# A change to a kernel

A Trainium2 kernel in raw Bass. Each change is traced through the code before it is run; then its result is given, and at the end why.

## The inputs

From the reference program:

~~~python
D_MODEL = 1024
BATCH = 1
SEQ = 512
DEPTH = 1
CHUNK = 64
HEAD_DIM = 64
SB_HEADS = 8
FOX_HEADS = 8
SB_WIDTH = SB_HEADS * HEAD_DIM
FOX_WIDTH = FOX_HEADS * HEAD_DIM
MIX_WIDTH = SB_WIDTH + FOX_WIDTH
FFN_HIDDEN = 2816
Q_BLOCK = 128
N_SUBLAYERS = 3
EPS = 1e-6
IN_COLS = 3 * SB_WIDTH + 4 * FOX_WIDTH + FOX_HEADS
kernel_name = 'hybrid_stickbreak_forgetting_macaron_block'
_drawn_inputs = setup_inputs
def setup_inputs(seed: int = 0) -> dict:
    key = jax.random.key(seed)
    ks = jax.random.split(key, 24)
    f32 = jnp.float32
    def nrm(k, shape, s):
        return jax.random.normal(k, shape, f32) * s
    def gain(k, shape):
        return 1.0 + 0.05 * jax.random.normal(k, shape, f32)
    d = D_MODEL
    return {
        'x': jax.random.normal(ks[0], (BATCH, SEQ, d), f32),
        'c': jax.random.normal(ks[1], (BATCH, d), f32),
        'w_ada': nrm(ks[2], (DEPTH, d, 3 * N_SUBLAYERS * d), 0.5 * d ** -0.5),
        'b_ada': nrm(ks[3], (DEPTH, 3 * N_SUBLAYERS * d), 0.02),
        'g_ffn1': gain(ks[4], (DEPTH, d)),
        'w_ffn1_up': nrm(ks[5], (DEPTH, d, 2 * FFN_HIDDEN), d ** -0.5),
        'w_ffn1_down': nrm(ks[6], (DEPTH, FFN_HIDDEN, d), FFN_HIDDEN ** -0.5),
        'g_mix': gain(ks[7], (DEPTH, d)),
        'w_in': nrm(ks[8], (DEPTH, d, IN_COLS), d ** -0.5),
        'b_forget': 2.0 + 0.5 * jax.random.normal(ks[9], (DEPTH, FOX_HEADS), f32),
        'g_fox_q': gain(ks[10], (DEPTH, HEAD_DIM)),
        'g_fox_k': gain(ks[11], (DEPTH, HEAD_DIM)),
        'g_sb_out': gain(ks[12], (DEPTH, SB_WIDTH)),
        'g_fox_out': gain(ks[13], (DEPTH, FOX_WIDTH)),
        'w_out': nrm(ks[14], (DEPTH, MIX_WIDTH, d), MIX_WIDTH ** -0.5),
        'g_ffn2': gain(ks[15], (DEPTH, d)),
        'w_ffn2_up': nrm(ks[16], (DEPTH, d, 2 * FFN_HIDDEN), d ** -0.5),
        'w_ffn2_down': nrm(ks[17], (DEPTH, FFN_HIDDEN, d), FFN_HIDDEN ** -0.5),
        'g_final': gain(ks[18], (d,)),
    }
def setup_inputs(seed=0):
    import zlib
    import numpy as np
    out = dict(_drawn_inputs(seed))
    spreads = {}
    factors = {'g_ffn1': 7.599,
     'g_mix': 3.992,
     'g_fox_q': 8.0,
     'g_fox_k': 8.0,
     'g_sb_out': 27.889,
     'g_fox_out': 42.478,
     'g_ffn2': 7.903}
    for name, (base, spread) in spreads.items():
        noise = np.random.default_rng([zlib.crc32(name.encode()), seed]).standard_normal(out[name].shape)
        drawn = base * np.exp(spread * noise) if base else spread * noise
        out[name] = __import__('jax').numpy.asarray(drawn.astype(out[name].dtype))
    for name, factor in factors.items():
        out[name] = (out[name] * factor).astype(out[name].dtype)
    return out
~~~

## The kernel

This version passes the check below. Parts that the changes do not touch are left out, as marked.

~~~python
from contextlib import ExitStack
import concourse.bass as bass
from concourse import mybir
ALU = mybir.AluOpType
ACT = mybir.ActivationFunctionType
F32 = mybir.dt.float32
F32R = mybir.dt.float32r
BF16 = mybir.dt.bfloat16
AX_X = mybir.AxisListType.X
EXP_LN_SET = "natural_log_exp_and_others"
P = 128
SEQ = 512
TB = SEQ // P
D = 1024
KC = D // P
FFN = 2816
FC = FFN // P
# ... lines 18 to 20 left out
EPS = 1e-6
# ... lines 22 to 27 left out
P1, P5, P2, P6, P7, P4, P3 = range(7)
# ... lines 29 to 55 left out
HALF = SEQ // 2
# ... lines 57 to 59 left out
DOWN_PIECES = tuple((name, *source, half, add) for name, first, second in (
    (S1, (0, 1), (1, 1)), (S2, (0, 0), (S1, None)), (S3, (0, 0), (0, 1)), (S4, (1, 0), (S2, None)))
    for add, source in enumerate((first, second)) for half in range(2))
# ... lines 63 to 139 left out
        c, part, half = queue[0]
# ... lines 141 to 191 left out
        before = units[p - 1] if p else None
# ... lines 193 to 255 left out
):
    ctx = ExitStack()
    with ctx:
# ... lines 259 to 295 left out
        small = keep("small", [P, 32])
# ... lines 297 to 309 left out
        ada_w = at("ada_w", [P, 2, D], F32, region + 2 * FC * SEQ * 4)
        ada_acc = at("ada_acc", [P, D], F32, region + 2 * FC * SEQ * 4 + 2 * D * 4)
        xr_nat = at("xr_nat", [P, TB, D], F32, region)
        x_nat = at("x_nat", [P, TB, D], F32, region + TB * D * 4)
        xr = at("xr", [P, KC, SEQ], F32, region + TB * D * 4)
        scale_line = at("scale_line", [P, 2, SEQ], F32, region + 2 * FC * SEQ * 4 + 3 * D * 4)
        vecs = at("vecs", [P, P], F32, region + 109056)
        ada_first = at("ada_first", [P, 4, KC, SEQ], F32, region + 2 * TB * D * 4)
        w2_hi = at("w2_hi", [P, SPLIT, WS], F32R, region)
        w2_lo = at("w2_lo", [P, SPLIT, WS], F32R, region + SPLIT * WS * 4)
        KB = 1024
# ... lines 321 to 347 left out
        y = at("y", [P, TB, D], F32, h_offset + 16 * KB)
        gfin_row = at("gfin_row", [P, D], F32, region + 22 * KB + 5632)
# ... lines 350 to 356 left out
        v_hi = keep("v_hi", [P, 2, 2 * TB, 3, HD], F32R)
        v_lo = keep("v_lo", [P, 2, 2 * TB, 3, HD], F32R)
# ... lines 359 to 386 left out
        assert region + 2 * FC * SEQ * 4 + 3 * D * 4 <= beyond + 3 * SEQ * 4
        w_sums = nc.dram_tensor("w_sums", (4 * SEQ, (FC - SEVEN0) * P), F32).ap()
        d_sums = nc.dram_tensor("d_sums", (4, K_HALF * P, SEQ), F32).ap()
        bank = [ctx.enter_context(nc.psum_tensor(f"bank{i}", [P, SEQ], F32)) for i in range(8)]
# ... lines 391 to 401 left out
        x_in = [sem(f"x_in{tb}") for tb in range(TB)]
        w_in_sem = [sem(f"w_loaded{i}") for i in range(RAW)]
        ada_in = [sem("ada_loaded0"), sem("ada_loaded1")]
        gfin_in = sem("gfin_in")
# ... lines 406 to 409 left out
        x_turned = sem("x_turned")
        x_upd, sq_done, sq_added = sem("x_upd"), sem("sq_done"), sem("sq_added")
# ... lines 412 to 414 left out
        silu_done, hid_f32, hid_hi_done, hid_done = (
            sem("silu_done"), sem("hid_f32"), sem("hid_hi_done"), sem("hid_done"))
# ... lines 417 to 440 left out
        t_sum, out_kept = sem("t_sum"), sem("out_kept")
        y_first, ms_half = sem("y_first"), sem("ms_half")
# ... lines 443 to 449 left out
        ssq_done, ms_done, fln_done, frstd_done, y_done, stored = (
            sem("ssq_done"), sem("ms_done"), sem("fln_done"), sem("frstd_done"), sem("y_done"), sem("stored"))
# ... lines 452 to 487 left out
        def k_made(j):
            if j >= SBJ:
                return nrm_hi, norm_of("k", j) + 1
            ci = [c for c, chunk in enumerate(CHUNKS) if chunk[0:2] == ("k", j)][0]
            until = STEPS.index(("evac", ci))
            return chunk_hi, 1 + sum({"v": 2, "q": 1, "k": 1, "g": 0}[CHUNKS[step[1]][0]]
                                     for step in STEPS[:until] if step[0] == "evac")
        def z_read(unit):
            return (d_ready, unit + 1) if unit < 5 * SBJ else (max_done, unit - 5 * SBJ + 1)
        def side(h):
            return slice(h * HALF, (h + 1) * HALF)
        def uses(f, q):
            return T_UP2 + 4 * (f - 1) + (2, 1, 3, 4)[q]
        def parts(f, n):
            return 3 * (f - SEVEN0) + n
        def half_of(buf, n, width=HALF):
            return buf[:, n * width:(n + 1) * width]
        kept_g1, kept_g2 = half_of(tmp_a[:, 0, :], 0), half_of(tmp_a[:, 0, :], 1)
        kept_c12, kept_c21 = half_of(tmp_a[:, 1, :], 0), half_of(tmp_a[:, 1, :], 1)
        def bank_of(f, what):
            return {"first": (0, 1), "sixth": (6, 3), "fifth": (7, 2)}[what][f % 2]
        def sum_of(f, what):
            return half_of(bank[bank_of(f, what)], 0)
        hid11, hid12, hid21, hid22 = (hid[:, k * K_HALF:(k + 1) * K_HALF, n * HALF:(n + 1) * HALF]
                              for k in range(2) for n in range(2))
        moving = {P1: hid11, P5: hid11, P2: hid21, P6: hid11, P7: hid12, P4: hid21, P3: hid22}
        t_made = {P5: 3, P6: 6, P7: 9, P4: 12}
        bank_set = {P1: (4, 5), P2: (4, 5), P5: (0, 7), P3: (0, 7), P6: (6, 1), P7: (6, 1), P4: (6, 1)}
# ... lines 516 to 522 stand in the diff
            return 3 * KC + sum(len(parts) for _, parts, _ in SETS[:s]) + (s > 2)
        def last_added(n):
            return added(len(SETS)) + n
        def chunk_done(i, n):
# ... lines 527 to 533 stand in the diff
                n += step[0] in ("stat", "decay")
                if step == until:
                    return n
        block = ctx.enter_context(nc.Block())
        @block.gpsimd
        def _(pool):
            g = nc.gpsimd
            made = [0]
            def link(ins):
                made[0] += 1
                ins.then_inc(consts, 1)
                pool.wait_ge(consts, made[0])
            def select(buf, compare, fill, base, width):
                link(g.affine_select(out=buf[:], in_=buf[:], compare_op=compare, fill=fill, base=base,
                                     pattern=[[-1, width]], channel_multiplier=1))
            for buf in (ident, ident_bf):
                link(g.memset(buf[:], 0.0))
                select(buf, ALU.not_equal, 1.0, 0, P)
            assert made[0] == N_IDENT
            for buf in (mask_strict, mask_causal, pair_mean, rowsel_f):
                link(g.memset(buf[:], 0.0))
            link(g.memset(ones[:], 1.0))
            select(mask_strict, ALU.is_gt, NEG, 0, P)
            select(mask_causal, ALU.is_ge, NEG, 0, P)
            for h in range(2):
                link(g.memset(pair_mean[h * HD:(h + 1) * HD, h * HD:(h + 1) * HD], 1.0 / HD))
            for base in (0, -32):
                select(rowsel_f, ALU.not_equal, 1.0, base, JOBS)
# ... lines 562 to 571 left out
            gate_a, gate_b = w_rows[0:SEQ, c0:FFN], w_rows[SEQ:D, c0:FFN]
            up_a, up_b = w_rows[0:SEQ, FFN + c0:2 * FFN], w_rows[SEQ:D, FFN + c0:2 * FFN]
# ... lines 574 to 579 left out
            def one_piece(dst, src, add):
# ... lines 581 to 584 left out
                if add:
                    ins = g.dma_start(dst, src, accum_op=ALU.add, max_dma_last_dim=2 * width)
# ... lines 587 to 605 left out
            def down_piece(name, k_half, c_half, half, add):
# ... lines 607 to 614 left out
                if add:
                    ins = g.dma_start(dst, src, accum_op=ALU.add, max_dma_last_dim=2048)
# ... lines 617 to 662 left out
        def _(sp):
            def load_w(t, slot, dst, src):
                sp.wait_ge(w_lo_done, t - RAW + 1)
                sp.dma_start(dst, src).then_inc(w_in_sem[slot], 16)
# ... lines 667 to 670 left out
            def load_up_first(n):
                c0 = n // 2 * P + n % 2 * FFN
                sp.dma_start(tile8(w_raw, n), up_v[0][:, :, c0:c0 + P]).then_inc(w_in_sem[n], 16)
            def load_ada(block, k):
                sp.wait_ge(ada_mul, KC * block + k - 1)
                sp.dma_start(ada_w[:, k % 2, :], ada_v[:, k, bass.ds(block * D, D)]).then_inc(ada_in[k % 2], 16)
            def load_pair(p, n):
                c0 = (p < 2) * D + p % 2 * SEQ
                sp.dma_start(ada_first[:, p, 2 * n:2 * n + 2, :], ada_v[:, 2 * n:2 * n + 2, c0:c0 + SEQ])\
# ... lines 680 to 683 left out
            for tb in range(TB):
                sp.dma_start(x_nat[:, tb, :], x[0, tb * P:(tb + 1) * P, :]).then_inc(x_in[tb], 16)
# ... lines 686 to 695 left out
            sp.dma_start(b_f[:], b_forget.rearrange("o h -> h o")).then_inc(fbias_in, 16)
            sp.dma_start(wf_raw[:], in_v[:, :, 7 * 512:7 * 512 + JOBS]).then_inc(wf_in, 16)
            sp.wait_ge(ada_mul, 2 * KC)
            with sp.Fori(0, UP_BLOCKS) as i:
# ... lines 700 to 704 left out
            with sp.Fori(0, 2) as i:
# ... lines 706 to 721 left out
            with sp.Fori(0, KC // RAW) as i:
# ... lines 723 to 727 left out
            def load_seven(f, q):
                n = f - SEVEN0
                if n == 0:
                    sp.wait_ge(w_used, T_UP2)
                elif n == 1:
                    sp.wait_ge(w_lo_done, T_UP2 + RAW)
                elif n == 2:
                    sp.wait_ge(w_used, T_UP2 + 4)
                else:
                    sp.wait_ge(w_used, uses(f - 3, q))
                if n == 0 and q == 1:
                    sp.wait_ge(sums_made, 16 * (N_PIECES + N_BEFORE))
# ... lines 740 to 745 left out
                sp.dma_start(up_raw[n % 3][q][:].rearrange("p (k n) -> p k n", n=P), src).then_inc(up_in[n % 3][q], 16)
            for f in range(SEVEN0, FC):
                for q in range(4):
                    load_seven(f, q)
            def load_down(t):
                i, n = divmod(t, 4)
                if t < 2:
                    sp.wait_ge(w_used, uses(FC - 3, 3))
                elif t < 4:
                    sp.wait_ge(w_used, uses(FC - 1, (0, 2)[t - 2]))
                elif t < D_RAW:
                    sp.wait_ge(w_used, T_DOWN2)
                    sp.wait_ge(hid_f32, 2 * FC)
                else:
                    sp.wait_ge(w_used, T_DOWN2 + t - D_RAW + 1)
                if i in (P1, P2, P4):
                    k_half, c_half = {P1: (0, 0), P2: (1, 0), P4: (1, 1)}[i]
                    k = k_half * K_HALF
                    src = down_v[1][:, k:k + K_HALF, c_half * SEQ + n * P:c_half * SEQ + (n + 1) * P]
                else:
                    name = {P5: S1, P6: S2, P7: S3, P3: S4}[i]
                    if n == 0:
                        sp.wait_ge(sums_made, 16 * (N_PIECES + {S1: 4, S2: 8, S3: 12, S4: 16}[name]))
                    src = d_sums[name].rearrange("(k p) n -> p k n", p=P)[:, :, n * P:(n + 1) * P]
                sp.dma_start(d_raw[t % D_RAW][:], src).then_inc(down_in[t % D_RAW], 16)
            for t in range(N_DOWN):
                load_down(t)
                if t == D_RAW:
                    sp.wait_ge(w_used, T_DOWN2)
# ... lines 775 to 781 stand in the diff
                sp.wait_ge(y_done, tb + 1)
                sp.dma_start(out[0, tb * P:(tb + 1) * P, 0:512], y[:, tb, 0:512]).then_inc(stored, 16)
            sp.wait_ge(stored, 16 * 6)
        @block.tensor
        def _(pe):
            mm = nc.tensor.matmul
            def three(dst, wh, wl, xh, xl, start, stop, skip=False):
                mm(dst, wh, xh, start=start, stop=False, skip_group_check=skip)
                mm(dst, wh, xl, start=False, stop=False, skip_group_check=skip)
                return mm(dst, wl, xh, start=False, stop=stop, skip_group_check=skip)
            def split_ready(t):
                pe.wait_ge(w_lo_done, t + 1)
            def scale_row(p, k):
                if k % 2 == 0:
                    pe.wait_ge(piece_in[p][k // 2], 16)
                last = mm(bank[4 + p][:], cond[:, k:k + 1].broadcast_to([P, P]), ada_first[:, p, k, :],
                          start=k == 0, stop=k == KC - 1)
                if k == KC - 1:
                    last.then_inc(row_up, 1)
            def scale_rest_row():
                pe.wait_ge(scale_rest, KC - ON_PE[SCALE_A])
                mm(bank[4 + SCALE_A][:], ones[:, 0:1].broadcast_to([P, P]), ada_acc[:, SEQ:2 * SEQ],
                   start=False, stop=True).then_inc(row_up, 1)
            def scale_columns(p):
                pe.wait_ge(row_kept, p + 1)
                for j in range(4):
                    last = mm(bank[7 - 3 * p][:, j:j + 1], scale_line[0:1, p, j * P:(j + 1) * P], ones[0:1, :],
# ... lines 809 to 827 left out
            def turn_x(k):
                if k >= 4:
                    pe.wait_ge(x_upd, k - 3)
                for tb in range(TB):
# ... lines 832 to 835 left out
                    if k == 0 and tb < TB - 1:
                        warm(3)
                last.then_inc(x_turned, 1)
            def turn_xr(k):
                if 3 <= k < KC - 1:
                    pe.wait_ge(x_upd, k + 2)
                elif k == KC - 1:
                    pe.wait_ge(xr_ready, 4)
                for tb in range(TB):
# ... lines 845 to 905 left out
            def up_pair(base, f, j, hid0):
                for half in range(2):
                    split_ready(base + 2 * f + half)
                    if half == 0:
                        pe.wait_ge(hid_f32, hid0 + f - 1)
# ... lines 911 to 928 left out
            for n in range(KC - 1):
                pe.wait_ge(x_upd, n + KC - 1)
# ... lines 931 to 940 left out
            pe.wait_ge(x_upd, n + KC - 1)
# ... lines 942 to 997 left out
            for step in STEPS:
                kind = step[0]
                if kind == "proj":
# ... lines 1001 to 1013 left out
                    if what == "v":
                        part = t - first_tile
                        for kk in range(2 * half, 2 * half + 2):
                            k = 4 * part + kk
                            for tb in range(TB):
# ... lines 1019 to 1084 left out
                elif kind == "values":
# ... lines 1086 to 1094 left out
                    for kb in range(TB):
                        q0 = min(kb, 2)
                        blocks = slice(3 * kb + q0, 3 * kb + TB)
                        vh, vl = (v[:, slot, 2 * kb + pl, h:h + 2, :] for v in (v_hi, v_lo))
                        ph, pl_ = (p[:, h, blocks, :] for p in (pt_hi, pt_lo))
                        last = three(bank[6][:, q0 * P:], vh, vl, ph, pl_, h == 0 and kb == 0,
                                     h == 1 and kb == TB - 1)
# ... lines 1102 to 1121 left out
            for n in range(4, KC - 1):
                pe.wait_ge(x_upd, 2 * KC + (n - 4 if n < 6 else n - 2) + 1)
# ... lines 1124 to 1129 left out
            pe.wait_ge(x_upd, 2 * KC + n - 1)
# ... lines 1131 to 1170 left out
            for f in range(SEVEN0, FC):
# ... lines 1172 to 1183 left out
                elif n == 1:
                    pe.wait_ge(hid_f32, FC + 2)
                else:
                    pe.wait_ge(c21_done, n - 1)
                product(sixth, f, 1, 0, *c_t2, True).then_inc(part_done, 1)
                if n == 0:
                    pe.wait_ge(combo_done, 2)
                elif n >= 2:
                    pe.wait_ge(c12_done, n - 1)
                product(fifth, f, 1, 1, *c_t1, True).then_inc(w_used, 1)
                pe.wait_ge(p1_done, n + 1)
                product(first, f, 0, 1, *b21, False).then_inc(w_used, 1)
                split_ready(t + 2)
                if n == 0:
                    pe.wait_ge(combo_done, 3)
                pe.wait_ge(u_done, n + 1)
                product(sixth, f, 2, 0, *c_t3, False).then_inc(part_done, 1)
                pe.wait_ge(p5_done, n + 1)
                product(fifth, f, 2, 1, *b22, False).then_inc(w_used, 1)
                split_ready(t + 3)
                if n == 0:
                    pe.wait_ge(combo_done, 4)
                pe.wait_ge(c22_part, n + 1)
                product(sixth, f, 3, 0, *c_t4, False).then_inc(w_used, 1)
            def down_chunk(i, n):
                dst = product_bank(i, n)
                opens = i in (P1, P5, P6) and n % 2 == 0 or (i, n) == (P3, 3)
                if i in (P2, P7, P4, P3):
                    pe.wait_ge(out_kept, evacuated({P2: 1, P7: 4, P4: 5, P3: 2}[i], (n | 1) + 1))
# ... lines 1213 to 1219 stand in the diff
                    if n == 0 and k in (0, 4, 8):
                        pe.wait_ge(hid_done, FC + 3 * i + k // 4 + 1)
                    last = three(dst, d_hi[t % D_HI][:, k, :], d_lo[t % D_RAW][:, k, :], x_hi[i % 2][:, k, :],
                                 x_lo[i % 2][:, k, :], opens and k == 0, k == K_HALF - 1, skip=True)
                    if (i, n, k) == (P3, 3, 5):
                        pe.wait_ge(x_upd, last_added(3))
                        for tb in range(2, TB):
                            turn_out(tb, 0, range(2, 3))
                last.then_inc(w_used, 1)
            def turn_out(tb, half, chunks):
                for b in chunks:
                    last = nc.tensor.transpose(turn_place(tb, half)[:, b * P:(b + 1) * P],
                                               xT[:, 4 * half + b, tb * P:(tb + 1) * P], ident[:])
                last.then_inc(x_turned, 1)
            for i in (P1, P5, P2, P6):
                for n in range(4):
                    down_chunk(i, n)
            pe.wait_ge(x_upd, added(4))
            for tb in range(2):
                turn_out(tb, 0, range(4))
            for i in (P7, P4):
# ... lines 1241 to 1252 stand in the diff
            down_chunk(P3, 3)
            pe.wait_ge(x_upd, last_added(4))
            pe.wait_ge(ssq_done, 8)
            for tb in range(2, TB):
                turn_out(tb, 0, range(3, 4))
        @block.scalar
        def _(act):
            a = nc.scalar.activation
            def split_hi(t, slot=None, raw=None, used=None):
                s = t % SPLIT if slot is None else slot
                r = t % RAW if raw is None else raw
                act.wait_ge(w_in_sem[r], landed(t, r))
                if used is not None:
                    act.wait_ge(w_used, used + 1)
                else:
                    act.wait_ge(w_used, t - SPLIT + 1)
                a(w_hi[:, s, :], w_raw[:, r, :], ACT.Copy).then_inc(w_hi_done, 1)
            def down_high(t):
                act.wait_ge(down_in[t % D_RAW], 16 * (t // D_RAW + (2 if t % D_RAW < 4 else 1)))
                if t in (1, 2):
                    act.wait_ge(w_used, uses(FC - 1, 2 * t - 2))
                elif t in (3, 4):
                    act.wait_ge(w_used, T_DOWN2)
                    act.wait_ge(hid_f32, 2 * FC)
                elif t >= D_HI:
                    act.wait_ge(w_used, T_DOWN2 + t - D_HI + 1)
                a(d_hi[t % D_HI][:], d_raw[t % D_RAW][:], ACT.Copy).then_inc(w_hi_done, 1)
            def keep_out(s, n):
# ... lines 1281 to 1283 left out
                if s >= 2:
                    act.wait_ge(x_upd, added(s - 1))
                a(out_part[s % 2][:, n, :], product_bank(i, n), ACT.Copy,
                  scale=(gate if sign > 0 else amp)[:, k0 + n:k0 + n + 1]).then_inc(out_kept, 1)
                if (s, n) == (2, 3):
                    a(last_fifth[:], product_bank(i, n), ACT.Copy, scale=amp[:, n:n + 1]).then_inc(out_kept, 1)
            def moving_high(i, j):
                k0, k1 = K_GROUPS[j]
                if i == P1:
                    act.wait_ge(hid_f32, FC + k1)
# ... lines 1294 to 1301 left out
                a(x_hi[i % 2][:, k0:k1, :], moving[i][:, k0:k1, :], ACT.Copy, scale=-1.0 if i == P3 else 1.0)\
# ... lines 1303 to 1311 left out
            def square_nat(tb):
                act.wait_ge(x_in[tb], 16)
                a((tmp_a if tb % 2 == 0 else tmp_b)[:].rearrange("p b n -> p (b n)"), x_nat[:, tb, :], ACT.Square,
                  accum_out=small[:, 16 + tb:17 + tb]).then_inc(nat_sq, 1)
            def keep_x(k):
                act.wait_ge(x_turned, k + 1)
                a(xT[:, k, :], bank[k % 4][:], ACT.Copy).then_inc(x_upd, 1)
            for tb in range(TB):
# ... lines 1320 to 1322 left out
            act.wait_ge(nat_sq, TB)
            a(small[:, 20:24], small[:, 16:20], ACT.Ln, bias=EPS, scale=1.0 / D).then_inc(nat_ln, 1)
            act.wait_ge(nat_ln, 1)
            a(small[:, 20:24], small[:, 20:24], ACT.Exp, scale=-0.5).then_inc(nat_rstd, 1)
# ... lines 1327 to 1363 left out
            def silu_left(f):
                act.wait_ge(w_used, uses(f, 0))
                act.wait_ge(hid_f32, FC + f)
# ... lines 1367 to 1373 left out
            def keep_xr(k):
                act.wait_ge(xr_turned, k + 1)
                if k == 0:
                    act.wait_ge(x_turned, KC)
# ... lines 1378 to 1409 left out
            def hidden_high(f, j, hid0):
                act.wait_ge(hid_f32, hid0 + f + 1)
# ... lines 1412 to 1433 left out
            for n in range(KC - 1):
                for part in range(3):
                    t = T_DOWN1 + 3 * n + part
                    if part == 2:
                        act.wait_ge(x_upd, n + KC + 1)
# ... lines 1439 to 1448 left out
            def side_square(s, h):
                act.wait_ge(*((x_left, s), (x_upd, (s + 1) * KC))[h])
                act.wait_ge(sq_added, (KC + 1) * (s - 1) + KC)
                a(tmp_a[:, 1, side(h)], xT[:, KC - 1, side(h)], ACT.Square).then_inc((sq_left, sq_done)[h], 1)
            def side_rstd(s, h, b):
                act.wait_ge((sum_left, sum_done)[h], s)
                a(rstd[:, side(h)], bank[b][:, 0:HALF], ACT.Ln, bias=EPS, scale=1.0 / D).then_inc((ln_left, ln_done)[h], 1)
# ... lines 1456 to 1484 left out
            for step in STEPS:
# ... lines 1486 to 1548 left out
                elif kind == "stat":
# ... lines 1550 to 1554 left out
                    a(rstd[:], bank[7][:], ACT.Ln, bias=EPS).then_inc(stat_read, 1)
# ... lines 1556 to 1594 left out
                elif kind == "prep":
# ... lines 1596 to 1600 left out
                    for s, (h, i, c0) in enumerate(UNITS[u]):
                        seg = buf[:, c0:c0 + (i + 1) * P]
                        last = a(seg, seg, ACT.Exp, bias=small[:, 4 * (unit % 2) + s:4 * (unit % 2) + s + 1],
                                 accum_out=small[:, 8 + 4 * (unit % 2) + s:9 + 4 * (unit % 2) + s])
# ... lines 1605 to 1618 left out
            for n in range(KC - 1):
# ... lines 1620 to 1623 left out
                act.wait_ge(x_upd, n + 2 * KC + 1)
# ... lines 1625 to 1683 left out
            nc.scalar.preload_act_table_set(EXP_LN_SET)
            down_high(2)
            act.wait_ge(gacc_done, 4)
            def square_out(tb, half, c0, c1, column):
                src = turn_place(tb, half)[:, c0:c1]
                a(y[:, tb, 512 * half + c0:512 * half + c1], src, ACT.Square, accum_out=small[:, column + tb:column + tb + 1])\
                    .then_inc(ssq_done, 1)
            def out_rstd(tb, column, ready):
                act.wait_ge(ms_done, ready)
                a(small[:, 28 + tb:29 + tb], small[:, column + tb:column + tb + 1], ACT.Ln, bias=small[:, 24 + tb:25 + tb],
                  scale=1.0 / D).then_inc(fln_done, 1)
                act.wait_ge(fln_done, tb + 1)
                a(small[:, 28 + tb:29 + tb], small[:, 28 + tb:29 + tb], ACT.Exp, scale=-0.5).then_inc(frstd_done, 1)
            for i in (P1, P5, P2, P6, P7, P4, P3):
                for n in range(4):
                    if i < P3:
                        for j in HIGH_STEPS[n]:
                            moving_high(i + 1, j)
                    if n % 2 == 0 and (i or n):
                        done = i if n else i - 1
                        for m in range(2):
                            for part, entry in enumerate(SETS):
                                if entry[0] == done:
                                    keep_out(part, 2 - n + m)
                    if 4 * i + n + LEAD < N_DOWN:
                        down_high(4 * i + n + LEAD)
                if i == P7:
# ... lines 1711 to 1727 stand in the diff
                square_out(tb, 0, 0, 384, 8)
            for tb in range(2, TB):
                act.wait_ge(x_turned, KC + tb + 9)
                square_out(tb, 0, 384, 512, 20)
            for tb in range(2, TB):
                act.wait_ge(ssq_done, tb + 7)
# ... lines 1734 to 1740 stand in the diff
        @block.vector
        def _(dve):
            v = nc.vector
            def split_lo(t, slot=None, raw=None):
                s = t % SPLIT if slot is None else slot
                r = t % RAW if raw is None else raw
                dve.wait_ge(w_hi_done, t + 1)
                v.tensor_tensor(w_lo[:, s, :], w_raw[:, r, :], w_hi[:, s, :].bitcast(F32), ALU.subtract)\
                    .then_inc(w_lo_done, 1)
            def down_low(t):
                dve.wait_ge(w_hi_done, T_DOWN2 + t + 1)
                v.tensor_tensor(d_lo[t % D_RAW][:], d_raw[t % D_RAW][:], d_hi[t % D_HI][:].bitcast(F32), ALU.subtract)\
                    .then_inc(w_lo_done, 1)
            def moving_sum(i, j):
                k0, k1 = K_GROUPS[j]
                rows = slice(k0, k1)
                if i == P5:
                    dve.wait_ge(hid_f32, FC + K_HALF)
                    dve.wait_ge(hid_done, FC + 1 + j)
                    ins = v.tensor_tensor(hid11[:, rows, :], hid12[:, rows, :], hid11[:, rows, :], ALU.subtract)
                elif i == P6:
                    dve.wait_ge(hid_f32, 2 * FC)
                    dve.wait_ge(hid_done, FC + 6)
                    ins = v.tensor_tensor(hid11[:, rows, :], hid22[:, rows, :], hid11[:, rows, :], ALU.subtract)
                elif i == P4:
                    dve.wait_ge(hid_done, FC + 9)
                    dve.wait_ge(t_sum, 4 + j)
# ... lines 1768 to 1772 left out
            def moving_low(i, j):
# ... lines 1774 to 1777 left out
                if i == P3:
# ... lines 1779 to 1782 left out
            def add_out(s, m):
                where = SETS[s][1][m]
                k0, h = x_part[where]
                dve.wait_ge(out_kept, evacuated(s, 4))
                dve.wait_ge(x_upd, added(s) + m)
                v.tensor_tensor(xT[:, k0:k0 + 4, side(h)], xT[:, k0:k0 + 4, side(h)], out_part[s % 2], ALU.add)\
                    .then_inc(x_upd, 1)
                if s == 2:
                    dve.wait_ge(out_kept, evacuated(3, 0))
                    v.tensor_tensor(xT[:, 3, side(1)], xT[:, 3, side(1)], last_fifth[:], ALU.add).then_inc(x_upd, 1)
            def last_update(n):
                dve.wait_ge(w_used, chunk_done(P3, n))
                dve.wait_ge(x_upd, last_added(n))
                v.scalar_tensor_tensor(xT[:, n, side(1)], product_bank(P3, n), amp[:, n:n + 1], xT[:, n, side(1)],
                                       ALU.mult, ALU.add).then_inc(x_upd, 1)
            v.memset(vecs[:], 0.0).then_inc(vec_zero, 1)
            v.memset(wf[:].bitcast(F32), 0.0).then_inc(wf_zero, 1)
            def ada_product(k, source, products):
                if k == 0:
                    ins = v.tensor_scalar(ada_acc[:], source, cond[:, 0:1], None, ALU.mult)
                else:
                    dve.wait_ge(ada_mul, products)
                    ins = v.scalar_tensor_tensor(ada_acc[:], source, cond[:, k:k + 1], ada_acc[:], ALU.mult, ALU.add)
                ins.then_inc(ada_mul, 1)
            def piece_product(p, k):
# ... lines 1808 to 1812 left out
                else:
                    dve.wait_ge(ada_mul, KC * (p - 2) + k)
                    ins = v.scalar_tensor_tensor(ada_acc[:, c0:c0 + SEQ], ada_first[:, p, k, :], cond[:, k:k + 1],
                                                 ada_acc[:, c0:c0 + SEQ], ALU.mult, ALU.add)
                ins.then_inc(ada_mul, 1)
            def scale_rest_product(k):
# ... lines 1819 to 1822 left out
                else:
# ... lines 1824 to 1826 left out
                    ins = v.scalar_tensor_tensor(acc, ada_first[:, SCALE_A, k, :], cond[:, k:k + 1], acc, ALU.mult, ALU.add)
                ins.then_inc(scale_rest, 1)
            def piece_sum(order, c0, b):
                dve.wait_ge(ada_col, order)
                v.tensor_tensor(ada[:, c0:c0 + 4], bank[b][:, 0:4], vcol[:, c0:c0 + 4], ALU.add).then_inc(ada_out, 1)
            def first_amp(half):
                dve.wait_ge(ada_out, half + 2)
                v.scalar_tensor_tensor(amp[:, 4 * half:4 * half + 4], ada[:, KC + 4 * half:KC + 4 * half + 4], 1.0,
                                       vcol[:, R_G[0] + 4 * half:R_G[0] + 4 * half + 4], ALU.add, ALU.mult)\
# ... lines 1836 to 1839 left out
            def ada_sum(block, columns):
                dve.wait_ge(ada_col, columns)
                for half in range(2):
                    v.tensor_reduce(small[:, 16 + 4 * half:20 + 4 * half],
                                           bank[4 + half][:].rearrange("p (j n) -> p j n", n=P), AX_X, ALU.add).then_inc(ada_red, 1)
                dve.wait_ge(ada_red, 2 * columns - 8)
                v.tensor_tensor(ada[:, bass.ds(KC * block, KC)], small[:, 16:24], vcol[:, bass.ds(KC * block, KC)], ALU.add)\
                    .then_inc(ada_out, 1)
            def coefficients(s):
                dve.wait_ge(ada_out, 3 * s + 4)
                v.scalar_tensor_tensor(amp[:], ada[:, (3 * s + 1) * KC:(3 * s + 2) * KC], 1.0, col(R_G[s], KC),
                                       ALU.add, ALU.mult).then_inc(coef, 1)
# ... lines 1852 to 1875 left out
            def sixth_plus_first(f):
                dve.wait_ge(part_done, parts(f, 2))
                dve.wait_ge(p1_done, f - SEVEN0 + 1)
                v.tensor_tensor(kept_u, sum_of(f, "sixth"), kept_p1[f % 2], ALU.add).then_inc(u_done, 1)
            def right_up(f):
                n = f - SEVEN0
                dve.wait_ge(part_done, parts(f, 3))
                v.tensor_tensor(kept_c22, sum_of(f, "sixth"), kept_p1[f % 2], ALU.add).then_inc(c22_part, 1)
                dve.wait_ge(c22_part, n + 1)
                dve.wait_ge(p5_done, n + 1)
                v.tensor_tensor(kept_c22, kept_c22, kept_p5[f % 2], ALU.add).then_inc(c22_done, 1)
            def right_gate(f):
# ... lines 1888 to 1890 left out
                if n == 0:
                    dve.wait_ge(hid_f32, FC + 2)
                else:
                    dve.wait_ge(g2_done, n)
                v.tensor_tensor(kept_c12, sum_of(f, "fifth"), kept_u, ALU.add).then_inc(c12_done, 1)
            def left_up(f):
                dve.wait_ge(w_used, uses(f, 3))
                v.tensor_tensor(kept_c21, sum_of(f, "sixth"), kept_p1[f % 2], ALU.add).then_inc(c21_done, 1)
            def both_hidden(f):
# ... lines 1900 to 1902 left out
                v.scalar_tensor_tensor(half_of(hid[:, f, :], 0), kept_c21, -1.0, kept_g1, ALU.mult, ALU.mult)
                dve.wait_ge(c22_done, n + 1)
                dve.wait_ge(g2_done, n + 1)
                v.scalar_tensor_tensor(half_of(hid[:, f, :], 1), kept_c22, -1.0, kept_g2, ALU.mult, ALU.mult)\
                    .then_inc(hid_f32, 1)
# ... lines 1908 to 1912 left out
            def h_full(k):
# ... lines 1914 to 1916 left out
                v.tensor_scalar(tmp[:, k % 4, :], xr[:, k, :], amp[:, k:k + 1], ada[:, k:k + 1], ALU.mult, ALU.add)\
# ... lines 1918 to 1923 left out
            def hidden_first(f):
                dve.wait_ge(silu_done, f + 1)
                dve.wait_ge(w_used, 2 * f + 2)
                v.tensor_tensor(tmp_b[:, f, :], tmp_a[:, f, :], bank[2 + f][:], ALU.mult).then_inc(hid_f32, 1)
# ... lines 1928 to 1932 left out
            v.tensor_scalar(cond[:], cond[:], 1.0, None, ALU.add).then_inc(cond_1, 1)
# ... lines 1934 to 1939 left out
            for tb in range(TB):
                v.tensor_scalar(xr_nat[:, tb, :], x_nat[:, tb, :], small[:, 20 + tb:21 + tb], None, ALU.mult)\
# ... lines 1942 to 1989 left out
            def hidden(base, f, j, hid0, first=False):
# ... lines 1991 to 1994 left out
                v.tensor_tensor(tmp_b[:, j, :], tmp_a[:, j, :], bank[2 + j][:], ALU.mult).then_inc(hid_f32, 1)
# ... lines 1996 to 2004 left out
            def start_squares(s):
                dve.wait_ge(hid_f32, FC)
# ... lines 2007 to 2010 left out
            def add_squares(s, n, j):
# ... lines 2012 to 2014 left out
                v.tensor_tensor(ssum[:], ssum[:], tmp_a[:, (j + 1) % 2, :], ALU.add).then_inc(sq_added, 1)
# ... lines 2016 to 2027 left out
            for n in range(KC - 1):
                i, j = divmod(n, 4)
                for part in range(3):
# ... lines 2031 to 2037 left out
                    if part == 2:
                        dve.wait_ge(w_used, t + 1)
                        v.scalar_tensor_tensor(xT[:, n, :], bank[j % 2][:], gate[:, n:n + 1], xT[:, n, :], ALU.mult, ALU.add)\
                            .then_inc(x_upd, 1)
# ... lines 2042 to 2047 left out
            def low_apart(i, hi, lo):
                dve.wait_ge(w_hi_done, T_MIX + i + 1)
                for c in range(2):
                    last = v.tensor_tensor(lo[c][:], half_of(w_raw[:, (T_MIX + i) % RAW, :], c, WS // 2),
                                           half_of(hi[:], c, WS // 2).bitcast(F32), ALU.subtract)
                last.then_inc(w_lo_done, 1)
            def side_square_added(s, h):
                dve.wait_ge(*((sq_left, s), (sq_done, s * KC))[h])
                dve.wait_ge(sq_added, s * (KC + 1))
                v.tensor_tensor(ssum[:, side(h)], ssum[:, side(h)], tmp_a[:, 1, side(h)], ALU.add).then_inc(sq_folded, 1)
            low_apart(0, w6_hi, w6_lo)
            def side_update(s, h):
                dve.wait_ge(*((left_done, s), (w_used, (T_MIX, T_UP2)[s - 1]))[h])
                n = KC - 1
                v.scalar_tensor_tensor(xT[:, n, side(h)], bank[(1, 3)[h]][:, 0:HALF], gate[:, n:n + 1], xT[:, n, side(h)],
                                       ALU.mult, ALU.add).then_inc((x_left, x_upd)[h], 1)
# ... lines 2064 to 2068 left out
            def side_low(s, h, k):
                dve.wait_ge(*((h_hi_left, KC * (s - 1) + k + 1), (h_hi_done, KC * s + k + 1))[h])
                v.scalar_tensor_tensor(h_lo[:, k, side(h)], h_f32[:, k, side(h)] if s == 2 else tmp[:, k % 4, side(h)],
                                       ada[:, 3 * KC * s + k:3 * KC * s + k + 1], h_hi[:, k, side(h)].bitcast(F32),
                                       ALU.add, ALU.subtract).then_inc((h_left, h_done)[h], 1)
# ... lines 2074 to 2103 left out
            for step in STEPS:
# ... lines 2105 to 2113 left out
                elif kind == "forget":
                    if step[1] == 0:
                        dve.wait_ge(f_logit, 1)
                        dve.wait_ge(fbias_in, 16)
                        v.tensor_scalar(f_z, bank[5][0:JOBS, :], b_f[:], None, ALU.add).then_inc(f_sum, 1)
                        dve.wait_ge(f_sum, 1)
                        v.tensor_tensor(f_z, bank[5][32:32 + JOBS, :], f_z, ALU.add).then_inc(f_sum, 1)
                    elif step[1] == 3:
# ... lines 2122 to 2125 left out
                        v.tensor_tensor_scan(f_e, f_z, f_e, 0.0, ALU.add, ALU.subtract).then_inc(f_dve, 1)
# ... lines 2127 to 2198 left out
                elif kind == "prep":
# ... lines 2200 to 2210 left out
                    else:
# ... lines 2212 to 2217 left out
                        for s, (h, i, c0) in enumerate(UNITS[u]):
                            n = (i + 1) * P
                            last = v.tensor_tensor_reduce(
                                out=buf[:, c0:c0 + n], in0=zb[:, c0:c0 + n], in1=f_keys[:, h, 0:n], scale=1.0,
                                scalar=-3.0e38, op0=ALU.subtract, op1=ALU.max, accum_out=small[:, s0 + s:s0 + s + 1])
# ... lines 2223 to 2225 left out
                        v.tensor_scalar(small[:, s0:s0 + ns], small[:, s0:s0 + ns], -1.0, None, ALU.mult)\
                            .then_inc(zf_ready, 1)
                elif kind == "sum" and step[1] < SBJ:
# ... lines 2229 to 2233 left out
                    for h, i, c0 in UNITS[u]:
                        n = (i + 1) * P
                        back = slice(c0 + n - 1, c0 - 1 if c0 else None, -1)
                        last = v.tensor_tensor_scan(buf[:, back], tmp_a[:, unit % 2, back], buf[:, back],
                                                    0.0, ALU.add, ALU.add)
# ... lines 2239 to 2241 left out
                elif kind == "sum":
# ... lines 2243 to 2247 left out
                    v.reciprocal(small[:, s0:s0 + ns], small[:, s0:s0 + ns]).then_inc(inv_done, 1)
                    dve.wait_ge(inv_done, fx + 1)
                    for s, (h, i, c0) in enumerate(UNITS[u]):
                        seg = buf[:, c0:c0 + (i + 1) * P]
                        last = v.tensor_scalar(seg, seg, small[:, s0 + s:s0 + s + 1], None, ALU.mult)
# ... lines 2253 to 2262 left out
            for n in range(KC - 1):
# ... lines 2264 to 2266 left out
                v.scalar_tensor_tensor(xT[:, n, :], bank[n if n < 4 else n % 2][:], gate[:, n:n + 1], xT[:, n, :],
                                       ALU.mult, ALU.add).then_inc(x_upd, 1)
# ... lines 2269 to 2304 left out
            v.tensor_tensor(c_b, b22, c_a, ALU.add).then_inc(combo_made, 1)
# ... lines 2306 to 2311 left out
            def hidden2_first(f):
                dve.wait_ge(silu_done, FC + f + 1)
                dve.wait_ge(w_used, T_UP2 + 2 * f + 2)
                v.tensor_tensor(hid[:, f, :], tmp_a[:, f, :], bank[2 + f][:], ALU.mult).then_inc(hid_f32, 1)
# ... lines 2316 to 2346 left out
            moving_low(P1, 1)
            down_low(0)
            moving_low(P1, 2)
            right_up(f)
            down_low(1)
            right_gate(f)
            left_up(f)
            both_hidden(f)
            moving_sum(P5, 0)
            down_low(2)
            moving_sum(P5, 1)
            moving_sum(P5, 2)
            def out_scaled(tb, half):
                cols = slice(half * 512, (half + 1) * 512)
                v.scalar_tensor_tensor(y[:, tb, cols], turn_place(tb, half)[:], small[:, 28 + tb:29 + tb],
                                       gfin_row[:, cols], ALU.mult, ALU.mult).then_inc(y_done, 1)
            for i in (P1, P5, P2, P6, P7, P4):
                for n in range(4):
                    for j in LOW_STEPS[n]:
                        moving_low(i + 1, j)
                    if 4 * i + n + LEAD < N_DOWN:
                        down_low(4 * i + n + LEAD)
                    if i in SUM_STEPS:
                        for j in SUM_STEPS[i][1][n]:
                            moving_sum(SUM_STEPS[i][0], j)
                    if i in ADD_STEPS:
                        for part in ADD_STEPS[i][n]:
# ... lines 2374 to 2401 stand in the diff
                dve.wait_ge(ms_half, tb - 1)
                v.scalar_tensor_tensor(small[:, 24 + tb:25 + tb], small[:, 8 + tb:9 + tb], 1.0 / D, small[:, 24 + tb:25 + tb],
                                       ALU.mult, ALU.add).then_inc(ms_done, 1)
            for tb in range(2, TB):
                dve.wait_ge(frstd_done, tb + 1)
                out_scaled(tb, 0)
_INS = ["x", "c", "w_ada", "b_ada", "g_ffn1", "w_ffn1_up", "w_ffn1_down", "g_mix", "w_in", "b_forget", "g_fox_q",
        "g_fox_k", "g_sb_out", "g_fox_out", "w_out", "g_ffn2", "w_ffn2_up", "w_ffn2_down", "g_final"]
_OUTS = [((1, SEQ, D), "float32")]
def kernel(**inputs):
    import numpy as _np
    import concourse.bacc as _bacc
    from concourse import mybir as _mybir
    from concourse.bass_utils import run_bass_kernel_spmd as _run
    nc = _bacc.Bacc("TRN2", target_bir_lowering=False, num_devices=1)
    arrays, args = {}, []
    for name in _INS:
        a = _np.ascontiguousarray(inputs[name])
        arrays[f"in_{name}_dram"] = a
        args.append(nc.dram_tensor(f"in_{name}_dram", a.shape, _mybir.dt.from_np(a.dtype), kind="ExternalInput").ap())
    for i, (shape, dtype) in enumerate(_OUTS):
        dt = _mybir.dt.from_np(_np.dtype(dtype))
        args.append(nc.dram_tensor(f"out_{i}_dram", shape, dt, kind="ExternalOutput").ap())
    hybrid_block_kernel(nc, *args)
    r = _run(nc, [arrays], core_ids=[0])
    return r.results[0]["out_0_dram"]
~~~

## The check

Each version is built for the chip and then run in the instruction-level simulator with its race detector on. The run must end, and the outputs must be finite and agree with the reference within bounds. A version can fail by a data race, a semaphore race, a deadlock, NaN or inf, wrong values, a read of memory that it has not written, or a refusal by the build. The simulator fills memory that was never written with NaN and refuses most reads of bytes that still belong to an earlier tile.

## Change 1, to the kernel above

~~~diff
--- before.py
+++ after.py
@@ -516,7 +516,7 @@
         x_part = {"x11": (0, 0), "x12": (0, 1), "x21": (4, 0), "x22": (4, 1)}
         out_part = [buf[:].rearrange("p a (b n) -> p (a b) n", n=HALF) for buf in (tmp_a, tmp_b)]
         def product_bank(i, n):
-            return half_of(bank[4], 0) if (i, n) == (P3, 3) else half_of(bank[bank_set[i][n // 2]], n % 2)
+            return half_of(bank[0], 0) if (i, n) == (P3, 3) else half_of(bank[bank_set[i][n // 2]], n % 2)
         def evacuated(s, n):
             return 4 * s + n + (s > 2 or s == 2 and n > 3)
         def added(s):
@@ -527,7 +527,7 @@
             last = n if (i, n) in ((P3, 2), (P3, 3)) else n | 1
             return T_DOWN2 + 4 * i + last + 1
         def turn_place(tb, half):
-            return bank[((2, 4), (3, 5), (2, 6), (3, 1))[tb][half]]
+            return bank[((2, 4), (3, 5), (6, 6), (1, 1))[tb][half]]
         def stat_uses(until):
             n = 0
             for step in STEPS:
@@ -775,7 +775,7 @@
                     sp.wait_ge(hid_f32, 2 * FC)
                     sp.dma_start(gfin_row[:], g_final.partition_broadcast(P)).then_inc(gfin_in, 16)
             for tb in range(2):
-                sp.wait_ge(y_first, tb + 1)
+                sp.wait_ge(y_first, tb + 3)
                 sp.wait_ge(y_done, tb + 1)
                 sp.dma_start(out[0, tb * P:(tb + 1) * P, :], y[:, tb, :]).then_inc(stored, 16)
             for tb in range(2, TB):
@@ -1213,7 +1213,7 @@
                 elif i == P5 and n == 0:
                     pe.wait_ge(hid_f32, 2 * FC)
                 if (i, n) == (P3, 3):
-                    pe.wait_ge(y_done, 1)
+                    pe.wait_ge(x_upd, last_added(2))
                 t = 4 * i + n
                 pe.wait_ge(w_lo_done, T_DOWN2 + t + 1)
                 for k in range(K_HALF):
@@ -1241,12 +1241,16 @@
                 for n in range(4):
                     down_chunk(i, n)
             down_chunk(P3, 0)
-            pe.wait_ge(x_upd, last_added(0))
-            for tb in range(TB):
+            pe.wait_ge(x_upd, added(6))
+            for tb in range(2, TB):
                 turn_out(tb, 1, range(4))
             down_chunk(P3, 1)
+            pe.wait_ge(x_upd, last_added(0))
+            for tb in range(2):
+                turn_out(tb, 1, range(4))
             down_chunk(P3, 2)
             pe.wait_ge(y_first, 2)
+            pe.wait_ge(ssq_done, 4)
             pe.wait_ge(x_upd, last_added(2))
             for tb in range(2, TB):
                 turn_out(tb, 0, range(2))
@@ -1711,17 +1715,16 @@
                     for tb in range(2):
                         act.wait_ge(x_turned, KC + tb + 1)
                         square_out(tb, 0, 0, 512, 16)
+            for tb in range(2, TB):
+                act.wait_ge(x_turned, KC + tb + 1)
+                square_out(tb, 1, 0, 512, 16)
             for tb in range(2):
-                act.wait_ge(x_turned, KC + tb + 3)
+                act.wait_ge(x_turned, KC + tb + 5)
                 act.wait_ge(ssq_done, tb + 1)
                 square_out(tb, 1, 0, 512, 20)
             for tb in range(2):
-                act.wait_ge(ssq_done, tb + 3)
+                act.wait_ge(ssq_done, tb + 5)
                 out_rstd(tb, 20, 2)
-            for tb in range(2, TB):
-                act.wait_ge(x_turned, KC + tb + 3)
-                act.wait_ge(ssq_done, tb + 1)
-                square_out(tb, 1, 0, 512, 16)
             for tb in range(2, TB):
                 act.wait_ge(x_turned, KC + tb + 7)
                 act.wait_ge(ssq_done, tb + 3)
@@ -1734,7 +1737,7 @@
                 out_rstd(tb, 20, tb + 1)
             for tb in range(2, TB):
                 act.wait_ge(frstd_done, tb + 1)
-                act.wait_ge(y_first, tb + 1)
+                act.wait_ge(y_first, tb - 1)
                 a(y[:, tb, 512:D], y[:, tb, 512:D], ACT.Copy, scale=small[:, 28 + tb:29 + tb]).then_inc(y_scaled, 1)
                 act.wait_ge(y_scaled, tb - 1)
                 act.dma_start(out[0, tb * P:(tb + 1) * P, 512:D], y[:, tb, 512:D]).then_inc(stored, 16)
@@ -2374,28 +2377,29 @@
                             add_out(part, int(i == P2 and part == 1))
             down_low(N_DOWN - 1)
             add_out(6, 0)
+            dve.wait_ge(hid_f32, 2 * FC)
+            dve.wait_ge(gfin_in, 16)
+            for tb in range(2, TB):
+                dve.wait_ge(ssq_done, tb + 1)
+                v.tensor_tensor(y[:, tb, 512:D], turn_place(tb, 1)[:], gfin_row[:, 512:D], ALU.mult).then_inc(y_first, 1)
+            for n in range(2):
+                last_update(n)
             for tb in range(2):
                 dve.wait_ge(ssq_done, tb + 1)
                 v.tensor_scalar(small[:, 24 + tb:25 + tb], small[:, 16 + tb:17 + tb], 1.0 / D, EPS, ALU.mult, ALU.add)\
                     .then_inc(ms_done, 1)
-            dve.wait_ge(gfin_in, 16)
+            for tb in range(2, TB):
+                dve.wait_ge(ssq_done, tb + 1)
+                v.tensor_scalar(small[:, 24 + tb:25 + tb], small[:, 16 + tb:17 + tb], 1.0 / D, EPS, ALU.mult, ALU.add)\
+                    .then_inc(ms_half, 1)
             for tb in range(2):
                 dve.wait_ge(frstd_done, tb + 1)
-                dve.wait_ge(hid_f32, 2 * FC)
                 cols = slice(0, 512)
                 v.scalar_tensor_tensor(y[:, tb, cols], turn_place(tb, 0)[:], small[:, 28 + tb:29 + tb],
                                        gfin_row[:, cols], ALU.mult, ALU.mult).then_inc(y_first, 1)
                 out_scaled(tb, 1)
-            for n in range(2):
-                last_update(n)
-            for tb in range(2, TB):
-                dve.wait_ge(ssq_done, tb + 3)
-                v.tensor_tensor(y[:, tb, 512:D], turn_place(tb, 1)[:], gfin_row[:, 512:D], ALU.mult).then_inc(y_first, 1)
-            last_update(2)
-            for tb in range(2, TB):
-                dve.wait_ge(ssq_done, tb + 3)
-                v.tensor_scalar(small[:, 24 + tb:25 + tb], small[:, 16 + tb:17 + tb], 1.0 / D, EPS, ALU.mult, ALU.add)\
-                    .then_inc(ms_half, 1)
+                if tb == 0:
+                    last_update(2)
             last_update(3)
             for tb in range(2, TB):
                 dve.wait_ge(ssq_done, tb + 5)
~~~

### Trace

1. The hunks in order.
 - `product_bank(P3, 3)` moves from bank 4 half 0 to bank 0 half 0.
 - `turn_place` for tb 2 becomes banks (6, 6) and for tb 3 (1, 1); these were (2, 6) and (3, 1).
 - The store on `sp` waits `y_first` tb+3 instead of tb+1.
 - `down_chunk(P3, 3)` waits `x_upd` last_added(2) instead of `y_done` 1.
 - PE turns tb 2, 3 half 1 after `x_upd` added(6), before chunk (P3, 1). It turns tb 0, 1 half 1 after that chunk and last_added(0), and adds a wait for `ssq_done` 4.
 - ACT squares tb 2, 3 half 1 before tb 0, 1 half 1, with new counts.
 - The ACT wait on `y_first` becomes tb-1.
 - DVE multiplies tb 2, 3 half 1 by `gfin_row` first, then runs last_update(0), (1), then the statistics, the tb 0, 1 outputs, and last_update(2) after tb 0.

2. Bank 0 for (P3, 3). Chunks (P3, 0) and (P3, 1) use bank 0 halves 0 and 1. Chunk (P3, 3) has `opens` true, so its first matmul clears the written bits of the whole bank. Could it destroy unread sums? last_update(0) and last_update(1) read bank 0 and each adds one to `x_upd`, from last_added(0) to last_added(2). The new wait asks for last_added(2), so both reads are finished. last_update(0) itself waits chunk_done(P3, 0) with `n | 1` = 1, so chunk 1 is done too. last_update(2) reads bank 7, which is disjoint. Closed.

3. `ssq_done` values. ACT gives 1, 2 (tb 0, 1 half 0), 3, 4 (tb 2, 3 half 1), 5, 6 (tb 0, 1 half 1), 7, 8 (tb 2, 3, columns 0 to 384), and 9, 10 (tb 2, 3, columns 384 to 512). DVE waits tb+1 = 3, 4 before `y[:, tb, 512:D]` is overwritten. out_rstd for tb 0, 1 waits tb+5 = 5, 6. The remaining counts of 7 to 10 are unchanged.

4. `y_first` values. DVE gives 1, 2 for tb 2, 3 and 3, 4 for tb 0, 1. ACT waits tb-1 = 1, 2 for tb 2, 3. The store waits tb+3 = 3, 4. PE waits 2 before writing half 0 of tb 2, 3 into banks 6 and 1, plus `ssq_done` 4. Both readers of the half 1 transposes, DVE and ACT, are therefore finished. This reuse closes.

5. `x_turned`: tb 0, 1 half 0 give KC+1, KC+2; tb 2, 3 half 1 give KC+3, KC+4; tb 0, 1 half 1 give KC+5, KC+6; then tb 2, 3 half 0 give KC+7 to KC+12. ACT waits KC+tb+1 = KC+3, KC+4 and KC+tb+5 = KC+5, KC+6. The counts match.

6. Is there a cycle? DVE needs ssq 3, 4; ACT needs KC+3, KC+4; PE needs added(6), given by earlier DVE work. Then last_update(0) needs chunk (P3, 1), which PE issues freely. DVE tb 0 needs frstd 1, hence ssq 5, hence PE's turn after last_added(0). Chunk (P3, 3) at k 5 needs last_added(3), from last_update(2), which needs only chunk (P3, 2) and tb 0's output. No cycle appears.

7. Are the xT rows ready at added(6)? The tables in SETS are left out, but `evacuated({P2: 1, P7: 4, P4: 5, P3: 2}...)` places set 2 on P5, set 4 on P6, set 5 on P7 and set 6 on P4. P4's weights are column half 1 and its moving buffer is hid21, so set 6 likely goes to x21, that is rows 4 to 7 of side 0. tb 2, 3 half 1 read rows 4 to 7 of side 1, which set 6 then does not touch. The source data is complete at added(6).

8. What do the destinations hold at that moment? turn_out(2, 1) writes bank 6 and turn_out(3, 1) writes bank 1. `bank_set` has `P4: (6, 1)`: chunks P4 0, 1 lie in bank 6 and chunks 2, 3 in bank 1. ACT reads them in keep_out(6, n) through `a(out_part[s % 2][:, n, :], product_bank(i, n), ...)`. The removed wait was last_added(0), reached only by add_out(6, 0), which waits `out_kept` evacuated(6, 4). It ordered all four reads before the transposes. added(6) is reached by set 5's add, which needs only evacuated(5, 4).

9. Does another wait cover keep_out(6, 2) and (6, 3)? In the ACT loop, `done = i if n else i - 1`: at (P4, 2) it issues keep_out(6, 0), (6, 1), and at (P3, 0) keep_out(6, 2), (6, 3). Before the turns, PE has in chunk (P3, 0):
 - `out_kept` evacuated(2, 2), an early value;
 - `w_lo_done` for t = 24. The preloads down_high(2) and down_low(2) before the loops give LEAD 3, so down_high(24) is issued at (P4, 1), before any keep_out(6, ...);
 - `hid_done` up to FC+21, from moving groups of P3 issued under `if i < P3`, the last at (P4, 3), still before (P3, 0).

 DVE's set 5 add lies inside the loop up to P4, where the last down_low is 26, from down_high(26) at (P4, 3). That is also before keep_out(6, 2). down_low(27), the first one that follows keep_out(6, 3), comes after the loop and after added(6).

10. So ACT's reads of bank 1 and PE's transposes of tb 3 into bank 1 have no ordering in the printed lines. PE can finish chunk P4 3, run chunk (P3, 0), and write bank 1 while ACT has not read columns 0 to 511 of it. The Trainium skill's PSUM page says two engines on the same bank and quadrant at once collide, and that PSUM must be guarded per bank. Bank 6 with keep_out(6, 0), (6, 1) may be covered if set 5's add comes late, but bank 1 is not.

11. Forecast. Counts, deadlock, bank 0 reuse and the data in xT hold up. The fault is the weakened wait before turn_out(3, 1): the write-after-read on bank 1 is unordered on every schedule, even if timing lets ACT finish first. A race detector that follows semaphores should report this before any output comparison.

Verdict before the run: it fails with a data race (chance of passing: 7 in 100).

### Result

The version failed with a data race.

~~~text
PsumBankConflict: PSUM bank conflict (core 0): PE WRITE(bank6) and the earlier Activation READ(bank6) both use PSUM bank 6, partitions 0-31, and nothing orders them: the earlier instruction is Activation instruction #808 and engine PE is only synchronized with Activation instructions through #806.
Prior Instruction I-9391 : ACT Activation wait:S[x_upd]>=31 out=[dt.float32@tmp_a_69_set+256:[[1024, 128], [1, 256]]] in=[dt.float32@bank6_set+256:[[512, 128], [1, 256]], 0, dt.float32@gate_64_set+5:[[8, 128], [1, 1]], 0] func=ActivationFunctionType.Copy  update:S[out_kept]++1
Current Instruction I-7359 :  PE Matmult wait:S[x_upd]>=32 out=[dt.float32@bank6_set:[[512, 128], [1, 128]]] in=[dt.float32@ident_53_set:[[128, 128], [1, 128]], dt.float32@xT_49_set+2304:[[4096, 128], [1, 128]]] start_tensor_calc=True stop_tensor_calc=True is_transpose=True tile_size=(128, 128) tile_position=(0, 0) 
~~~

## Trying a fix

Steps 8 to 10 found it. The message's `x_upd` 32 is `added(6)`, PE's wait, and the reader with `gate` offset 5 at `x_upd` 31 is `keep_out(6, 1)`. Bank 6 is unordered too, not only bank 1; `out_kept` must reach `evacuated(6, 4)`.

~~~diff
--- before.py
+++ after.py
@@ -1243,4 +1243,5 @@
             down_chunk(P3, 0)
             pe.wait_ge(x_upd, added(6))
+            pe.wait_ge(out_kept, evacuated(6, 4))
             for tb in range(2, TB):
                 turn_out(tb, 1, range(4))
~~~

`evacuated(6, 4)` is 29, the count `add_out(6, 0)` already waits for, so all four reads of banks 6 and 1 precede the transposes, without waiting for that add. `keep_out(6, 2)` and `keep_out(6, 3)` need earlier chunks and `added(5)`, not these transposes, so no cycle appears. The later counts of `ssq_done`, `y_first`, `x_turned` and `x_upd` agree on a recount. The risk left is a fault behind this first one, perhaps in an overlap set by left-out lines. Chance of passing: 88 in 100.

The patched version passed the check.

The pass confirms that the one wait, with the rest of the change kept, removes the reported conflict; the patched version was not run on a chip. It cures the fault. It gives up a small overlap: tb 2's transposes into bank 6 need only `evacuated(6, 2)`, yet also wait for the bank 1 reads. The forecast's "earlier chunks" as a need of `keep_out` rests on left-out lines. No other printed place needs the same mend.

## Why change 1 failed

The Trainium skill's PSUM page decides the case: two engines on one bank and quadrant need an order, here the semaphore chain from the last reader. Before the change `last_added(0)` gave it, since `add_out(6, 0)` follows all four reads. On a chip the overlap can raise a collision and corrupt the read, or the transpose can replace sums not yet read. How often that would occur is not run.

The trace in hindsight. The forecast was right about the fault, and steps 8 to 10 decided it. Step 6 is false in "needs only chunk (P3, 2) and tb 0's output": `last_update(2)` also waits `x_upd` `last_added(2)`, given earlier on DVE by `last_update(1)`, so no cycle follows. Step 8's "which needs only evacuated(5, 4)" is incomplete in the same way: `add_out` also waits `x_upd` `added(5)`, which does not cover the set 6 reads either. Step 10 left bank 6 open with "may be covered if set 5's add comes late"; the result reports bank 6 as not covered, and the bank 1 pair, which has the same missing wait, goes unreported. Step 7's set mapping was inferred with `SETS` left out, and the operand `gate` offset 5 agrees with it. Step 9's LEAD of 3 was inferred from the preloads, since its definition is left out. Its "the last at (P4, 3)" rests on the left-out `HIGH_STEPS`, and the message speaks against it: ACT would issue a group there after `keep_out(6, 1)`, and the `hid_done` wait in chunk (P3, 0) would then most likely have ordered that read before the transposes. The patched version's pass bears out the finding of steps 2 to 6 that the bank 0 reuse, the counts and the order hold up in the check.

To carry over. When a write to PSUM moves earlier or its wait is weakened, list the last accesses by other engines to each bank and quadrant that it writes, and check that the new count, or another wait already on the writing engine, comes after every such access.
